# Hybrid block: recurrent and sparse-attention mixers, projection, gated convolutional feed-forward, normalisation

A Trainium2 kernel in Tile, and a series of changes to it. Each change is traced through the code, then its result is given.

The kernel streams the large weight matrices as a list of `parts`: `emit_load` brings a load into a `raw` slot, `emit_split` turns it into `hi` and `lo` F32R tiles, and the tensor engine multiplies those with split activations, mostly from `acts`. Except under `mm_cmp` and `mm_tail`, which use `ps_s`, a group's sum collects in one two-bank `ps_mm` tile, and its `post` function evacuates it when the last k-tile is done. Longer work such as `attention`, `lru`, `recurrence` and `norm_x` is written as generators on lanes, and `run_stream` advances them by a modelled clock `now`, so that their code is emitted between the matmuls. Order on the chip comes from the tracked reads and writes of each tile in emission order, and slots of a tag are handed on when all accessors of the earlier tile are done. The attention and recurrence outputs go through `w_out` into the residual `xr`, which then passes the feed-forward in three pieces and the last normalisation.

## The inputs

The reference program's inputs, by name, type and shape:

~~~text
x: float32 [1, 256, 2048]
g_mix: float32 [1, 2048]
w_in: float32 [1, 2048, 4632]
lru_conv_w: float32 [1, 4, 1024]
lru_conv_b: float32 [1, 1024]
lru_wa: float32 [1, 8, 128, 128]
lru_ba: float32 [1, 1024]
lru_wx: float32 [1, 8, 128, 128]
lru_bx: float32 [1, 1024]
lru_lambda: float32 [1, 1024]
cmp_pe_k: float32 [1, 32, 128]
cmp_w1_k: float32 [1, 4096, 128]
cmp_b1_k: float32 [1, 128]
cmp_w2_k: float32 [1, 128, 128]
cmp_pe_v: float32 [1, 32, 128]
cmp_w1_v: float32 [1, 4096, 128]
cmp_b1_v: float32 [1, 128]
cmp_w2_v: float32 [1, 128, 128]
g_lru_out: float32 [1, 1024]
g_attn_out: float32 [1, 1024]
w_out: float32 [1, 2048, 2048]
g_ffn: float32 [1, 2048]
w_up: float32 [1, 2048, 12288]
ffn_conv_w: float32 [1, 3, 6144]
ffn_conv_b: float32 [1, 6144]
w_down: float32 [1, 6144, 2048]
g_final: float32 [2048]
~~~

## The kernel

This version passes the check below.

~~~python
from collections import deque
from contextlib import ExitStack
import concourse.bass as bass
import concourse.tile as tile
from concourse import mybir
from concourse._compat import with_exitstack
from concourse.masks import make_causal_mask, make_identity
F32 = mybir.dt.float32
F32R = mybir.dt.float32r
AF = mybir.ActivationFunctionType
OP = mybir.AluOpType
AX = mybir.AxisListType
P = 128
S = 256
NB = S // P
D = 2048
KT = D // P
LRU = 1024
HEADS = 8
KVH = 2
GQA = HEADS // KVH
FF = 3 * D
NC = 15
CB = 32
CS = 16
EPS = 1e-6
NEG = -1e30
QSCALE = 128 ** -0.5
LOAD = 2048
PART = 1024
LOOK_LOAD = 5
LOOK_SPLIT = 2
FF_CUT = 3
PACE = 655
TAIL = 8
C_X, C_G, C_Q, C_KC, C_VC, C_KS, C_VS, C_KW, C_VW, C_BG = (
    0, 1024, 2048, 3072, 3328, 3584, 3840, 4096, 4352, 4608)
class Part:
    def __init__(self, load, k0, nk, cols, mm, post):
        self.load, self.k0, self.nk, self.cols = load, k0, nk, cols
        self.mm, self.post, self.pre = mm, post, None
        self.hi = self.lo = None
class Lane:
    def __init__(self):
        self.tasks, self.due = deque(), 0
    def add(self, task):
        self.tasks.append(task)
    def run(self, now):
        while self.tasks and self.due <= now:
            try:
                self.due = max(self.due, now - PACE) + next(self.tasks[0])
            except StopIteration:
                self.tasks.popleft()
    def drain(self):
        for t in self.tasks:
            for _ in t:
                pass
        self.tasks.clear()
@with_exitstack
def hymba_block(ctx, tc, x, g_mix, w_in, lru_conv_w, lru_conv_b, lru_wa, lru_ba, lru_wx, lru_bx, lru_lambda,
                cmp_pe_k, cmp_w1_k, cmp_b1_k, cmp_w2_k, cmp_pe_v, cmp_w1_v, cmp_b1_v, cmp_w2_v,
                g_lru_out, g_attn_out, w_out, g_ffn, w_up, ffn_conv_w, ffn_conv_b, w_down, g_final, out):
    nc = tc.nc
    PSUM = bass.MemoryType.PSUM
    pool = lambda name, bufs=1, **kw: ctx.enter_context(tc.tile_pool(name=name, bufs=bufs, **kw))
    cst = pool("cst")
    resp = pool("res")
    acts = pool("acts", 2 * KT // 4)
    rawp = pool("raw", 3)
    hip = pool("hi", 4)
    lop = pool("lo", 4)
    sm = pool("sm", 2)
    ev = pool("ev", 1)
    ps_mm = pool("ps_mm", 2, space=PSUM)
    ps_s = pool("ps_s", 2, space=PSUM)
    ps_t = pool("ps_t", 2, space=PSUM)
    mm = nc.tensor.matmul
    tt = nc.vector.tensor_tensor
    stt = nc.vector.scalar_tensor_tensor
    ts = nc.vector.tensor_scalar
    act = nc.scalar.activation
    ident = cst.tile([P, P], F32, name="ident")
    make_identity(nc, ident)
    xr = resp.tile([P, NB, D], F32, name="xr")
    x3 = x[0].rearrange("(b p) c -> p b c", p=P)
    def load_x(cg):
        nc.sync.dma_start(xr[:, :, cg * 512:(cg + 1) * 512], x3[:, :, cg * 512:(cg + 1) * 512])
    gm_row = cst.tile([KT, P], F32, name="gm_row")
    load_x(0)
    nc.scalar.dma_start(gm_row, g_mix[0].rearrange("(k p) -> k p", p=P))
    warm = rawp.tile([P, LOAD], F32, name="raw")[:, :256]
    nc.vector.memset(warm, 0.0)
    wps = ps_s.tile([P, 512], F32, name="s")
    for _ in range(4):
        mm(wps[:, :256], lhsT=warm[:, :P], rhs=warm, start=True, stop=True)
    mixctx, cmpctx = ExitStack(), ExitStack()
    mix = mixctx.enter_context(tc.tile_pool(name="mix", bufs=1))
    cmpp = cmpctx.enter_context(tc.tile_pool(name="cmpp", bufs=1))
    rows = cmpp.tile([98, P], F32, name="rows")
    frow = cmpp.tile([96, 2, P], F32, name="frow")
    perow = cmpp.tile([64, P], F32, name="perow")
    r128 = lambda v: v.rearrange("(k p) -> k p", p=P)
    def load_vectors():
        q = nc.gpsimd
        q.dma_start(perow[0:32], cmp_pe_k[0])
        q.dma_start(perow[32:64], cmp_pe_v[0])
        q.dma_start(rows[80:81], cmp_b1_k)
        q.dma_start(rows[81:82], cmp_b1_v)
        q.dma_start(rows[0:32], lru_conv_w[0].rearrange("t (k p) -> (t k) p", p=P))
        for r, v in ((32, lru_conv_b), (40, lru_ba), (48, lru_bx), (56, lru_lambda), (64, g_lru_out), (72, g_attn_out)):
            q.dma_start(rows[r:r + 8], r128(v[0]))
        q.dma_start(rows[82:98], r128(g_ffn[0]))
        q.dma_start(frow[:, 0], ffn_conv_w[0, 0:2].rearrange("t (k p) -> (t k) p", p=P))
        q.dma_start(frow[0:48, 1], r128(ffn_conv_w[0, 2]))
        q.dma_start(frow[48:96, 1], r128(ffn_conv_b[0]))
    load_vectors()
    ones = cst.tile([P, 1], F32, name="ones")
    nc.vector.memset(ones, 1.0)
    cmask = cst.tile([P, P], F32, name="cmask")
    make_causal_mask(nc, cmask, mask_val=NEG)
    cval = cst.tile([P, NB, NC], F32, name="cval")
    cneg = cst.tile([P, NB, NC], F32, name="cneg")
    nc.vector.memset(cval, 1.0)
    for b in range(NB):
        nc.gpsimd.affine_select(cval[:, b], cval[:, b], compare_op=OP.is_ge, fill=0.0, base=b * P - (CB - 1),
                                pattern=[[-CS, NC]], channel_multiplier=1)
    ts(cneg, cval, -1.0, -NEG, op0=OP.add, op1=OP.mult)
    gm = cst.tile([P, KT], F32, name="gm")
    vec = cst.tile([P, 98], F32, name="vec")
    fvec = cst.tile([P, 2, 96], F32, name="fvec")
    pe = cst.tile([P, 64], F32, name="pe")
    cols = lambda dst, src, n: (lambda t: (nc.tensor.transpose(t[:, :n], src, ident[:n, :n]),
                                           nc.vector.tensor_copy(dst, t[:, :n])))(ps_t.tile([P, 512], F32, name="pt"))
    cols(gm, gm_row, KT)
    conv_w = lambda tap, t: vec[:, tap * 8 + t:tap * 8 + t + 1]
    conv_b = lambda t: vec[:, 32 + t:33 + t]
    g_lru = lambda t: vec[:, 64 + t:65 + t]
    g_att = lambda t: vec[:, 72 + t:73 + t]
    g_ff = lambda t: vec[:, 82 + t:83 + t]
    f_w = lambda tap, t: fvec[:, tap // 2, (tap % 2) * 48 + t:(tap % 2) * 48 + t + 1]
    f_b = lambda t: fvec[:, 1, 48 + t:49 + t]
    def inv_sqrt(v, y):
        w = v.shape[-1]
        r = sm.tile([P, w], F32, name="rms_r")
        t = sm.tile([P, w], F32, name="rms_t")
        nc.vector.reciprocal(r, v)
        tc.keep_in_program_order(act(r, r, AF.Sqrt))
        if w == 1:
            stt(t, r, v, r, op0=OP.mult, op1=OP.mult)
        else:
            tt(t, r, r, op=OP.mult)
            tt(t, t, v, op=OP.mult)
        ts(t, t, -0.5, 1.5, op0=OP.mult, op1=OP.add)
        tt(y, r, t, op=OP.mult)
    def inv_rms(total, n, name):
        v = sm.tile(total.shape, F32, name="rms_v")
        y = cst.tile(total.shape, F32, name=name)
        ts(v, total, 1.0 / n, EPS, op0=OP.mult, op1=OP.add)
        inv_sqrt(v, y)
        return y
    def across(rs, name):
        t = ps_t.tile([P, 512], F32, name="pt")
        for b in range(NB):
            mm(t[:, b * P:(b + 1) * P], lhsT=rs[:, b:b + 1].to_broadcast([P, P]), rhs=ident, start=True, stop=True)
        r = cst.tile([P, S], F32, name=name)
        nc.vector.tensor_copy(r, t[:, :S])
        return r
    def over_pair(r):
        return r.unsqueeze(1).to_broadcast([P, 2, S])
    def split_new():
        return acts.tile([P, 4, 2, S], F32R, name="act")
    def scratch_new():
        return split_new().bitcast(F32)
    def two_parts(dst, src, gain=None):
        hi, lo = dst[:, 0], dst[:, 1]
        if gain is None:
            act(hi, src, AF.Copy)
            tt(lo, src, hi.bitcast(F32), op=OP.subtract)
        else:
            act(hi, src, AF.Copy, scale=gain)
            stt(lo, src, gain, hi.bitcast(F32), op0=OP.mult, op1=OP.subtract)
    def transpose_in(cg, g, dst):
        for pair in range(2):
            t = ps_t.tile([P, 512], F32, name="pt")
            for j in range(2):
                c = cg * 512 + (pair * 2 + j) * P
                for b in range(NB):
                    nc.tensor.transpose(t[:, j * S + b * P:j * S + (b + 1) * P], xr[:, b, c:c + P], ident)
            for j in range(2):
                i = pair * 2 + j
                two_parts(dst[:, i], t[:, j * S:(j + 1) * S], g(cg * 4 + i))
    junk = cst.tile([P, 512], mybir.dt.bfloat16, name="junk")
    def squares(dst, cg):
        for b in range(NB):
            tc.keep_in_program_order(
                act(junk, xr[:, b, cg * 512:(cg + 1) * 512], AF.Square, accum_out=dst[:, b, cg:cg + 1]))
    parts = []
    lanes = {n: Lane() for n in ("x", "att", "lru", "gate")}
    def group(w, c0, ncols, kts, mm_fn, post, cuts=None, row0=0):
        part_k = PART // ncols
        load_k = LOAD // ncols // part_k * part_k
        cuts = cuts or [min(load_k, kts - k) for k in range(0, kts, load_k)]
        state, mine = {}, []
        for i, n in enumerate(cuts):
            k = sum(cuts[:i])
            src = w[row0 + k * P:row0 + (k + n) * P, c0:c0 + ncols].rearrange("(k p) c -> p k c", p=P)
            ld = {"src": src, "n": n, "cols": ncols, "k0": k, "tile": None, "room": None}
            for j in range(0, n, part_k):
                m = min(part_k, n - j)
                mine.append(Part(ld, k + j, m, ncols, (mm_fn, state, kts), post if k + j + m == kts else None))
        parts.extend(mine)
        return mine
    def emit_load(ld):
        size = ld["n"] * ld["cols"]
        room, at = ld["room"] or ({}, 0)
        t = room["t"] if at else rawp.tile([P, LOAD], F32, name="raw")
        room["t"] = t
        ld["tile"] = t[:, at:at + size].rearrange("p (k c) -> p k c", k=ld["n"])
        nc.sync.dma_start(ld["tile"], ld["src"])
    def emit_split(p):
        if p.pre:
            p.pre()
        i = p.k0 - p.load["k0"]
        src = p.load["tile"][:, i:i + p.nk].rearrange("p k c -> p (k c)")
        hi = hip.tile([P, PART], F32R, name="hi")
        lo = lop.tile([P, PART], F32R, name="lo")
        n = p.nk * p.cols
        act(hi[:, :n], src, AF.Copy)
        tt(lo[:, :n], src, hi[:, :n].bitcast(F32), op=OP.subtract)
        p.hi = hi[:, :n].rearrange("p (k c) -> p k c", k=p.nk)
        p.lo = lo[:, :n].rearrange("p (k c) -> p k c", k=p.nk)
    def run_stream():
        il = isp = 0
        now = 0
        for i, p in enumerate(parts):
            while il < len(parts) and il <= i + LOOK_LOAD:
                if parts[il].load["tile"] is None:
                    emit_load(parts[il].load)
                if il in on_load:
                    on_load[il]()
                il += 1
            while isp < len(parts) and isp <= i + (1 if i < 9 else LOOK_SPLIT if i < len(parts) - 9 else 3):
                emit_split(parts[isp])
                isp += 1
            fn, state, kts = p.mm
            for j in range(p.nk):
                fn(p, j, p.k0 + j, state, kts)
                now += PACE * p.cols // 256
                if p.post and j == p.nk - 1:
                    p.post(state)
                for lane in lanes.values():
                    lane.run(now)
    on_load = {}
    def mm_weights_still_plain(src):
        def fn(p, j, k, st, kts):
            if k == 0:
                st["ps"] = ps_mm.tile([P, 2, 512], F32, name="mm")
            a = src(k)
            for m in range(2):
                o = st["ps"][:, m, :S]
                wh, wl = p.hi[:, j, m * P:(m + 1) * P], p.lo[:, j, m * P:(m + 1) * P]
                mm(o, lhsT=wh, rhs=a[:, 0], start=k == 0, stop=False)
                mm(o, lhsT=wh, rhs=a[:, 1], start=False, stop=False)
                mm(o, lhsT=wl, rhs=a[:, 0], start=False, stop=k == kts - 1)
        return fn
    def mm_weights_still(src):
        def fn(p, j, k, st, kts):
            if k == 0:
                st["ps"] = ps_mm.tile([P, 2, 512], F32, name="mm")
            a = src(k)
            last = k == kts - 1
            for m in range(2):
                o = st["ps"][:, m]
                wh, wl = p.hi[:, j, m * P:(m + 1) * P], p.lo[:, j, m * P:(m + 1) * P]
                both = lambda: mm(o, lhsT=wh, rhs=a.rearrange("p a s -> p (a s)"), start=k == 0, stop=last)
                if not last:
                    both()
                mm(o[:, S:], lhsT=wl, rhs=a[:, 0], start=False, stop=False)
                if last:
                    both()
        return fn
    def halves(dst, ps):
        t = ev.tile([P, 2, S], F32, name="ev")
        nc.scalar.copy(t, ps[:, :, S:])
        tt(dst, ps[:, :, :S], t, op=OP.add)
    def normed(a, rs):
        nc.gpsimd.tensor_tensor(a, a, over_pair(shared[rs]), op=OP.mult)
    def mm_weights_move(src):
        def fn(p, j, k, st, kts):
            if k == 0:
                st["ps"] = ps_mm.tile([P, 2, 512], F32, name="mm")
            for b in range(NB):
                moving(st["ps"][:, b, :p.cols], src(k), b, p, j, k, kts)
        return fn
    def moving(o, a, b, p, j, k, kts, keep=lambda ins: ins):
        h, l = a[:, 0, b * P:(b + 1) * P], a[:, 1, b * P:(b + 1) * P]
        keep(mm(o, lhsT=h, rhs=p.hi[:, j], start=k == 0, stop=False))
        mm(o, lhsT=h, rhs=p.lo[:, j], start=False, stop=False)
        mm(o, lhsT=l, rhs=p.hi[:, j], start=False, stop=k == kts - 1)
    xT = []
    xss = cst.tile([P, NB, 4], F32, name="xss")
    shared = {}
    def ready_x(cg):
        xT.append(split_new())
        transpose_in(cg, lambda k: gm[:, k:k + 1], xT[cg])
    def norm_x():
        for cg in range(4):
            squares(xss, cg)
            yield 2000
        cols(pe, perow, 64)
        cols(vec, rows, 98)
        cols(fvec[:, 0], frow[:, 0], 96)
        cols(fvec[:, 1], frow[:, 1], 96)
        tot = sm.tile([P, NB], F32, name="tot")
        nc.vector.tensor_reduce(tot, xss, axis=AX.X, op=OP.add)
        shared["rs"] = inv_rms(tot, D, "rs")
        yield 3000
        shared["rsb"] = across(shared["rs"], "rsb")
        rsq = cst.tile([P, S], F32, name="rsbq")
        nc.vector.tensor_scalar_mul(rsq, shared["rsb"], QSCALE)
        shared["rsbq"] = rsq
        rsh = cst.tile([P, NB], F32, name="rsh")
        nc.vector.tensor_scalar_mul(rsh, shared["rs"], 0.5)
        shared["rsh"] = rsh
        blocks(0)
        yield 1000
        blocks(1)
    tiles_of = lambda src: (lambda k: src[k // 4][:, k % 4])
    still_x, move_x = mm_weights_still_plain(tiles_of(xT)), mm_weights_move(tiles_of(xT))
    kcat = mix.tile([P, KVH, 2, S], F32, name="kcat")
    vnat = [mix.tile([P, NB, 2, 256], F32R, name=f"vnat{i}") for i in range(2)]
    qT = mix.tile([P, HEADS, S], F32, name="qT")
    gates = mix.tile([P, NB, 24], F32, name="gates")
    kcmp = mix.tile([P, KVH * NC], F32, name="kcmp")
    vcmp = [mix.tile([NC, KVH, P], F32R, name=f"vcmp{i}") for i in range(2)]
    kvc = cmpp.tile([P, 2, KVH, S], F32, name="kvc")
    w2 = cmpp.tile([P, 2, P], F32, name="w2")
    kbs = [cmpp.tile([P, CB, 2, KVH * NC], F32R, name=f"kbs{i}") for i in range(2)]
    NST = 4 * KVH * NC
    def post_cmp_in(which):
        def post(st):
            nc.vector.tensor_copy(kvc[:, which], st["ps"][:, :, :S])
        return post
    def blocks(which):
        nc.gpsimd.tensor_tensor(kvc[:, which], kvc[:, which], over_pair(shared["rsb"]), op=OP.mult)
        src = kvc[:, which].rearrange("p v (n l) -> p l v n", l=CS)
        kb = cmpp.tile([P, CB, KVH * NC], F32, name="kb")
        dst = kb.rearrange("p l (v n) -> p l v n", v=KVH)
        for half in range(2):
            for v in range(KVH):
                off = pe[:, which * CB + half * CS:which * CB + (half + 1) * CS]
                nc.gpsimd.tensor_tensor(dst[:, half * CS:(half + 1) * CS, v], src[:, :, v, half:half + NC],
                                        off.unsqueeze(2).to_broadcast([P, CS, NC]), op=OP.add)
        act(kbs[which][:, :, 0], kb, AF.Copy)
        tt(kbs[which][:, :, 1], kb, kbs[which][:, :, 0].bitcast(F32), op=OP.subtract)
    def mm_cmp(which):
        def fn(p, j, k, st, kts):
            if k % 2:
                return
            if k == 0:
                st["ps"] = ps_s.tile([P, 512], F32, name="s")
            o = st["ps"][:NST, :2 * P]
            w = kbs[which][:, k:k + 2].rearrange("p l a n -> p (l a n)")
            for m, src in enumerate((p.hi, p.lo)):
                mm(o, lhsT=w, rhs=src[:, j:j + 2].rearrange("p k c -> p (k c)"), start=k == 0 and m == 0,
                   stop=k == kts - 2 and m == 1)
        return fn
    def post_cmp(which):
        n = KVH * NC
        def post(st):
            lanes["x"].add(finish_cmp(st["ps"]))
        def finish_cmp(ps):
            ho = cmpp.tile([NST, 2 * P], F32, name="ho")
            nc.vector.tensor_copy(ho, ps[:NST, :2 * P])
            yield 2000
            t = ps_t.tile([P, 512], F32, name="pt")
            nc.tensor.transpose(t[:, :NST], ho[:, P:], ident[:NST, :NST])
            nc.tensor.transpose(t[:, :NST // 2], ho[:NST // 2, :P], ident[:NST // 2, :NST // 2])
            h = cmpp.tile([P, n], F32, name="h")
            nc.vector.tensor_reduce(h, t[:, :NST].rearrange("p (a n) -> p n a", a=4), axis=AX.X, op=OP.add)
            hT = cmpp.tile([P, n], F32, name="hT")
            act(hT, h, AF.Gelu_apprx_tanh, bias=vec[:, 80 + which:81 + which])
            yield 4000
            t = ps_t.tile([P, 512], F32, name="pt")
            if which == 0:
                mm(t[:, :n], lhsT=w2[:, 0], rhs=hT, start=True, stop=True)
                nc.vector.tensor_copy(kcmp, t[:, :n])
            else:
                for v in range(KVH):
                    o = t[:NC, v * P:(v + 1) * P]
                    mm(o, lhsT=hT[:, v * NC:(v + 1) * NC], rhs=w2[:, 1], start=True, stop=True)
                src = t[:NC, :KVH * P].rearrange("p (v d) -> p v d", v=KVH)
                act(vcmp[0], src, AF.Copy)
                tt(vcmp[1], src, vcmp[0].bitcast(F32), op=OP.subtract)
                cmpctx.close()
                open_mixers()
        return post
    def post_keys(br):
        def post(st):
            tt(kcat[:, :, br], st["ps"][:, :, :S], over_pair(shared["rsb"]), op=OP.mult)
        return post
    ready = set()
    def post_values(br):
        def post(st):
            ready.add(br)
            for b in range(NB):
                src, rs = st["ps"][:, b, :256], shared["rs"][:, b:b + 1]
                act(vnat[0][:, b, br], src, AF.Copy, scale=rs)
                stt(vnat[1][:, b, br], src, rs, vnat[0][:, b, br].bitcast(F32), op0=OP.mult, op1=OP.subtract)
            if br == 1:
                for b in range(NB):
                    act(gates[:, b], st["ps"][:, b, 256:280], AF.Tanh, scale=shared["rsh"][:, b:b + 1])
                ts(gates, gates, 0.5, 0.5, op0=OP.mult, op1=OP.add)
        return post
    def post_q(i):
        def post(st):
            tt(qT[:, 2 * i:2 * i + 2], st["ps"][:, :, :S], over_pair(shared["rsbq"]), op=OP.mult)
            if i % 2 == 1:
                yA.append(split_new())
                for b in range(NB):
                    lanes["att"].add(attention(i // 2, b))
        return post
    yA, yL = [], []
    att_sq = cst.tile([P, S], F32, name="att_sq")
    late = {}
    def open_mixers():
        late["at"] = mixctx.enter_context(tc.tile_pool(name="at", bufs=1))
        late["lr"] = mixctx.enter_context(tc.tile_pool(name="lr", bufs=1))
        lam = vec[:, 56:64]
        t = [sm.tile([P, 8], F32, name=f"sp{i}") for i in range(4)]
        sp = cst.tile([P, 8], F32, name="sp")
        stt(t[0], lam, -1.0, lam, op0=OP.mult, op1=OP.max)
        act(t[0], t[0], AF.Exp, scale=-1.0)
        ts(t[1], t[0], 2.0, None, op0=OP.add)
        nc.vector.reciprocal(t[1], t[1])
        tt(t[1], t[0], t[1], op=OP.mult)
        tt(t[2], t[1], t[1], op=OP.mult)
        ts(t[3], t[2], 1.0 / 17, None, op0=OP.mult)
        for n in (15, 13, 11, 9, 7, 5, 3):
            stt(t[3], t[3], 1.0 / n, t[2], op0=OP.add, op1=OP.mult)
        stt(t[3], t[3], 1.0, t[1], op0=OP.add, op1=OP.mult)
        ts(t[0], lam, -1.0, 0.0, op0=OP.mult, op1=OP.max)
        stt(sp, t[3], 2.0, t[0], op0=OP.mult, op1=OP.add)
        late["sp2"] = cst.tile([P, 8], F32, name="sp2")
        late["sp4n"] = cst.tile([P, 8], F32, name="sp4n")
        late["vh"] = cst.tile([P, 16], F32, name="vh")
        nc.vector.tensor_scalar_mul(late["sp2"], sp, 2.0)
        nc.vector.tensor_scalar_mul(late["sp4n"], sp, -4.0)
        nc.vector.tensor_scalar_mul(late["vh"], vec[:, 40:56], 0.5)
    def attention(g, b):
        while "at" not in late:
            yield PACE
        at = late["at"]
        nk = b + 1
        qs = slice(b * P, (b + 1) * P)
        nm = sm.tile([P, GQA, 2], F32, name="nm")
        tot = sm.tile([P, GQA, 3], F32, name="at_tot")
        cf = sm.tile([P, GQA, 3], F32, name="cf")
        c = ps_s.tile([P, 512], F32, name="s")
        c4 = c[:, :GQA * 16].rearrange("p (h n) -> p h n", h=GQA)[:, :, :NC]
        for h in range(GQA):
            mm(c4[:, h], lhsT=qT[:, g * GQA + h, qs], rhs=kcmp[:, g * NC:(g + 1) * NC], start=True, stop=True)
        pc = at.tile([P, GQA, NC], F32, name="pc")
        cm = sm.tile([P, GQA], F32, name="cm")
        tt(pc, c4, cneg[:, b].unsqueeze(1).to_broadcast([P, GQA, NC]), op=OP.add)
        nc.vector.tensor_reduce(cm, pc, axis=AX.X, op=OP.max)
        tt(pc, pc, cm.unsqueeze(2).to_broadcast([P, GQA, NC]), op=OP.subtract)
        act(pc, pc, AF.Exp)
        nc.vector.tensor_reduce(tot[:, :, 0], pc, axis=AX.X, op=OP.add)
        tt(pc, pc, cval[:, b].unsqueeze(1).to_broadcast([P, GQA, NC]), op=OP.mult)
        yield 700
        w = nk * P
        hpb = 2 // nk
        pr = at.tile([P, GQA, 2, S], F32, name="pr")
        for h0 in range(0, GQA, hpb):
            s = ps_s.tile([P, 512], F32, name="s")
            s4 = s.rearrange("p (h r k) -> p h r k", h=hpb, r=2)
            for i in range(hpb):
                mm(s4[:, i], lhsT=qT[:, g * GQA + h0 + i, qs], rhs=kcat[:, g, :, :w], start=True, stop=True)
            diag = s4[:, :, :, w - P:].rearrange("p h r k -> p (h r) k")
            tt(diag, diag, cmask.unsqueeze(1).to_broadcast([P, hpb * 2, P]), op=OP.add)
            nc.vector.tensor_reduce(nm[:, h0:h0 + hpb], s4, axis=AX.X, op=OP.max, negate=True)
            for i in range(hpb):
                for r in range(2):
                    act(pr[:, h0 + i, r, :w], s4[:, i, r], AF.Exp, bias=nm[:, h0 + i, r:r + 1],
                        accum_out=tot[:, h0 + i, r + 1:r + 2])
            yield 1400
        yield 1000
        nc.vector.reciprocal(cf, tot)
        tt(cf, cf, gates[:, b, g * GQA * 3:(g + 1) * GQA * 3].rearrange("p (h r) -> p h r", r=3), op=OP.mult)
        tt(pc, pc, cf[:, :, 0:1].to_broadcast([P, GQA, NC]), op=OP.mult)
        for r in range(2):
            for h in range(GQA):
                (nc.gpsimd.tensor_scalar if r else ts)(pr[:, h, r, :w], pr[:, h, r, :w], cf[:, h, r + 1:r + 2], None, op0=OP.mult)
            yield 1500
        while len(ready) < 2:
            yield PACE
        o = ps_s.tile([P, 512], F32, name="s")
        steps = [(r, k) for r in range(2) for k in range(nk)] + [None]
        before = None
        def weigh(job, first, last):
            kp, p, v = job
            mm(o, lhsT=v[0], rhs=p[0][:kp], start=first, stop=False)
            mm(o, lhsT=v[0], rhs=p[1][:kp], start=False, stop=False)
            mm(o, lhsT=v[1], rhs=p[0][:kp], start=False, stop=last)
        for n, step in enumerate(steps):
            t = ps_t.tile([P, 512], F32, name="pt")
            kp = P if step else NC
            for h in range(GQA):
                src = pr[:, h, step[0], step[1] * P:(step[1] + 1) * P] if step else pc[:, h]
                nc.tensor.transpose(t[:kp, h * P:(h + 1) * P], src, ident)
            pT = [at.tile([P, 512], F32R, name=f"pT{n % 2}{i}") for i in range(2)]
            act(pT[0][:kp], t[:kp], AF.Copy)
            tt(pT[1][:kp], t[:kp], pT[0][:kp].bitcast(F32), op=OP.subtract)
            if before:
                weigh(before, n == 1, False)
            before = kp, pT, [v[:, step[1], step[0], g * P:(g + 1) * P] if step else c[:, g] for v, c in zip(vnat, vcmp)]
            yield 2000
        weigh(before, False, True)
        yield 900
        sq = at.tile([P, 512], F32R, name="pT00").bitcast(F32)
        act(sq, o, AF.Square)
        for h in range(GQA):
            two_parts(yA[g][:, h, :, qs], o[:, h * P:(h + 1) * P], g_att(g * GQA + h))
        nc.gpsimd.tensor_tensor(sq[:, :256], sq[:, :256], sq[:, 256:], op=OP.add)
        nc.gpsimd.tensor_tensor(sq[:, :P], sq[:, :P], sq[:, P:256], op=OP.add)
        if g == 0:
            nc.gpsimd.tensor_copy(att_sq[:, qs], sq[:, :P])
        else:
            nc.gpsimd.tensor_tensor(att_sq[:, qs], att_sq[:, qs], sq[:, :P], op=OP.add)
        yield 1500
        if g == 1 and b == NB - 1:
            yield 5000
            shared["rsA"] = channel_rms(att_sq, "rsA")
    def channel_rms(sq, name):
        t = ps_t.tile([P, 512], F32, name="pt")
        for b in range(NB):
            mm(t[:, b:b + 1], lhsT=sq[:, b * P:(b + 1) * P], rhs=ones, start=True, stop=True)
        tot = sm.tile([P, NB], F32, name="tot")
        nc.vector.tensor_copy(tot, t[:, :NB])
        return inv_rms(tot, LRU, name)
    lru_sq = cst.tile([P, S], F32, name="lru_sq")
    halfway = []
    gated = []
    def post_lru_x(i):
        def post(st):
            xp = late["lr"].tile([P, 2, S + 3], F32, name="xp")
            nc.gpsimd.memset(xp[:, :, 0:3], 0.0)
            tt(xp[:, :, 3:], st["ps"][:, :, :S], over_pair(shared["rsb"]), op=OP.mult)
            lanes["lru"].add(lru(i, xp))
        return post
    def lru(i, xp):
        lr = late["lr"]
        if i % 2 == 0:
            halfway.append(scratch_new())
        mine = halfway[i // 2][:, (i % 2) * 2:(i % 2) * 2 + 2]
        q, iu = mine[:, :, 0], mine[:, :, 1]
        u = lr.tile([P, 2, S], F32, name="u")
        u2 = [lr.tile([P, 2, S], F32R, name=f"u{n}") for n in range(2)]
        e = lr.tile([P, 2, S], F32, name=f"gt{i}")
        r = q
        wg2 = [lr.tile([P, 2, 2, P], F32R, name=f"wg{n}") for n in range(2)]
        wg = q.rearrange("p j (h e) -> p j h e", h=2)
        nc.gpsimd.dma_start(wg[:, 0], lru_wa[0, 2 * i:2 * i + 2].rearrange("h p e -> p h e"))
        nc.gpsimd.dma_start(wg[:, 1], lru_wx[0, 2 * i:2 * i + 2].rearrange("h p e -> p h e"))
        act(wg2[0], wg, AF.Copy)
        tt(wg2[1], wg, wg2[0].bitcast(F32), op=OP.subtract)
        for m in range(2):
            t = 2 * i + m
            nc.gpsimd.tensor_scalar(u[:, m], xp[:, m, 0:S], conv_w(0, t), conv_b(t), op0=OP.mult, op1=OP.add)
            for tap in range(1, 4):
                stt(u[:, m], xp[:, m, tap:tap + S], conv_w(tap, t), u[:, m], op0=OP.mult, op1=OP.add)
            act(u2[0][:, m], u[:, m], AF.Copy)
            tt(u2[1][:, m], u[:, m], u2[0][:, m].bitcast(F32), op=OP.subtract)
            yield 1500
        yield 700
        for m in range(2):
            t = 2 * i + m
            gp = ps_t.tile([P, 512], F32, name="pt")
            for j in range(2):
                o = gp[:, j * S:(j + 1) * S]
                mm(o, lhsT=wg2[0][:, j, m], rhs=u2[0][:, m], start=True, stop=False)
                mm(o, lhsT=wg2[0][:, j, m], rhs=u2[1][:, m], start=False, stop=False)
                mm(o, lhsT=wg2[1][:, j, m], rhs=u2[0][:, m], start=False, stop=True)
            act(r[:, m], gp[:, :S], AF.Tanh, scale=0.5, bias=late["vh"][:, t:t + 1])
            act(iu[:, m], gp[:, S:], AF.Tanh, scale=0.5, bias=late["vh"][:, 8 + t:9 + t])
            act(e[:, m], r[:, m], AF.Exp, scale=late["sp4n"][:, t:t + 1], bias=late["sp4n"][:, t:t + 1])
            act(r[:, m], r[:, m], AF.Tanh, scale=late["sp2"][:, t:t + 1], bias=late["sp2"][:, t:t + 1])
            yield 1300
        stt(q, e, 1.0, r, op0=OP.add, op1=OP.mult)
        stt(iu, iu, 1.0, u, op0=OP.add, op1=OP.mult)
        yield 1300
    def post_lru_g(i):
        def post(st):
            gt = late["lr"].tile([P, 2, S], F32, name=f"gt{i}")
            tt(gt, st["ps"][:, :, :S], over_pair(shared["rsb"]), op=OP.mult)
            gated.append(gt)
            if i == 3:
                lanes["lru"].add(recurrence())
        return post
    def recurrence():
        room = scratch_new()
        ms = [room[:, :, h] for h in range(2)]
        for m, w in zip(ms, halfway):
            stt(m, w[:, :, 0], 2.0, w[:, :, 0], op0=OP.subtract, op1=OP.mult)
            nc.gpsimd.tensor_scalar(w[:, :, 0], w[:, :, 0], -1.0, 1.0, op0=OP.mult, op1=OP.add)
        yield 2600
        for m in ms:
            act(m, m, AF.Sqrt, scale=-0.25)
        yield 1500
        for m, w in zip(ms, halfway):
            tt(w[:, :, 1], w[:, :, 1], m, op=OP.mult)
            yield 1500
            for j in range(4):
                nc.vector.tensor_tensor_scan(m[:, j], w[:, j, 0], w[:, j, 1], 0.0, op0=OP.mult, op1=OP.add)
            yield 2000
        for gt in gated:
            act(gt, gt, AF.Gelu_apprx_tanh)
        yield 2000
        for i, gt in enumerate(gated):
            tt(gt, gt, ms[i // 2][:, (i % 2) * 2:(i % 2) * 2 + 2], op=OP.mult)
            if i % 2 == 0:
                yL.append(split_new())
            for m in range(2):
                two_parts(yL[i // 2][:, (i % 2) * 2 + m], gt[:, m], g_lru(2 * i + m))
            yield 1500
            for m in range(2):
                if i == 0 and m == 0:
                    nc.gpsimd.tensor_tensor(lru_sq, gt[:, 0], gt[:, 0], op=OP.mult)
                else:
                    nc.gpsimd.tensor_tensor(gt[:, m], gt[:, m], gt[:, m], op=OP.mult)
                    nc.gpsimd.tensor_tensor(lru_sq, lru_sq, gt[:, m], op=OP.add)
            yield 1000
        yield 5000
        shared["rsL"] = channel_rms(lru_sq, "rsL")
    hT = []
    hss = cst.tile([P, NB, 4], F32, name="hss")
    def post_out(kind, cg):
        def post(st):
            if cg == 0 and kind == 1:
                for lane in lanes.values():
                    lane.drain()
                mixctx.close()
            sl = slice(cg * 512, (cg + 1) * 512)
            for b in range(NB):
                stt(xr[:, b, sl], st["ps"][:, b], shared["rsL" if kind else "rsA"][:, b:b + 1], xr[:, b, sl], op0=OP.mult, op1=OP.add)
            if kind == 1:
                hT.append(split_new())
                transpose_in(cg, g_ff, hT[cg])
                squares(hss, cg)
                if cg == 3:
                    tot = sm.tile([P, NB], F32, name="tot")
                    nc.vector.tensor_reduce(tot, hss, axis=AX.X, op=OP.add)
                    shared["rsb2"] = across(inv_rms(tot, D, "rs2"), "rsb2")
                    late["ff"] = ctx.enter_context(tc.tile_pool(name="ff", bufs=2))
                    late["gf"] = pool("tail").tile([P, D], F32, name="gf")
                    nc.gpsimd.dma_start(late["gf"], bass.AP(tensor=g_final.tensor, offset=g_final.offset, ap=[[0, P], [1, D]]))
        return post
    FT = FF // P // FF_CUT
    aT = []
    fss = cst.tile([P, NB, 4], F32, name="fss")
    def post_up_u(t0):
        def post(st):
            ff = late["ff"]
            up = ff.tile([P, 2, S + 2], F32, name="up")
            cv = ff.tile([P, 2, S], F32, name="cv")
            nc.gpsimd.memset(up[:, :, 0:2], 0.0)
            halves(up[:, :, 2:], st["ps"])
            normed(up[:, :, 2:], "rsb2")
            for m in range(2):
                t = t0 + m
                ts(cv[:, m], up[:, m, 0:S], f_w(0, t), None, op0=OP.mult)
                stt(cv[:, m], up[:, m, 1:1 + S], f_w(1, t), cv[:, m], op0=OP.mult, op1=OP.add)
                stt(cv[:, m], up[:, m, 2:2 + S], f_w(2, t), cv[:, m], op0=OP.mult, op1=OP.add)
                act(cv[:, m], cv[:, m], AF.Gelu_apprx_tanh, bias=f_b(t))
            normed(cv, "rsb2")
            late["cv"] = cv
        return post
    def post_up_v(t0):
        def post(st):
            cv = late["cv"]
            i = t0 % FT
            if i % 4 == 0:
                aT.append(split_new())
            v = late["ff"].tile([P, 2, S], F32, name="v")
            halves(v, st["ps"])
            tt(v, v, cv, op=OP.mult)
            two_parts(aT[t0 // 4][:, i % 4:i % 4 + 2].rearrange("p k a s -> p a k s"), v)
        return post
    def post_down(piece, cg):
        sl = slice(cg * 512, (cg + 1) * 512)
        def post(st):
            tt(xr[:, :, sl], st["ps"], xr[:, :, sl], op=OP.add)
            if piece == FF_CUT - 1:
                squares(fss, cg)
                for b in range(NB):
                    nc.gpsimd.tensor_tensor(xr[:, b, sl], xr[:, b, sl], late["gf"][:, sl], op=OP.mult)
                if cg == 2:
                    nc.vector.tensor_reduce(fpre, fss[:, :, :3], axis=AX.X, op=OP.add)
                    ts(fpre, fpre, 1.0 / D, EPS, op0=OP.mult, op1=OP.add)
                    act(junk[:, 0:1], ones, AF.Sqrt)
        return post
    fpre = cst.tile([P, NB], F32, name="fpre")
    def mm_tail(p, j, k, st, kts):
        if k == 0:
            st["ps"] = [ps_s.tile([P, 512], F32, name="s") for _ in range(NB)]
            st["rest"] = []
        rest = k >= kts - TAIL
        def one(b, p, j, k):
            moving(st["ps"][b], last_act(k), b, p, j, k, kts, tc.keep_in_program_order)
        one(0, p, j, k)
        if rest:
            st["rest"].append((p, j, k))
        else:
            one(1, p, j, k)
        if k == kts - 1:
            finish(0, st)
            for q in st["rest"]:
                one(1, *q)
            finish(1, st)
    def finish(b, st):
        sl = slice(3 * 512, 4 * 512)
        h = xr[:, b, sl]
        v = sm.tile([P, 1], F32, name="fin_v")
        rs = sm.tile([P, 1], F32, name="fin_rs")
        tt(h, st["ps"][b], h, op=OP.add)
        act(junk, h, AF.Square, accum_out=fss[:, b, 3:4])
        ts(v, fss[:, b, 3:4], 1.0 / D, fpre[:, b:b + 1], op0=OP.mult, op1=OP.add)
        inv_sqrt(v, rs)
        o3 = out[0].rearrange("(b p) c -> p b c", p=P)
        act(xr[:, b, 0:512], xr[:, b, 0:512], AF.Copy, scale=rs)
        nc.vector.tensor_scalar_mul(xr[:, b, 512:1024], xr[:, b, 512:1024], rs)
        nc.sync.dma_start(o3[:, b, 0:1024], xr[:, b, 0:1024])
        act(xr[:, b, 1024:1536], xr[:, b, 1024:1536], AF.Copy, scale=rs)
        stt(h, h, rs, late["gf"][:, sl], op0=OP.mult, op1=OP.mult)
        nc.scalar.dma_start(o3[:, b, 1024:], xr[:, b, 1024:])
    wi, wo, wu, wd = w_in[0], w_out[0], w_up[0], w_down[0]
    def by_turns(a, b):
        n = len(parts) - len(a) - len(b)
        parts[n:] = [p for pair in zip(a, b) for p in pair]
        for p, q in zip(parts[n::2], parts[n + 1::2]):
            room = {}
            p.load["room"], q.load["room"] = (room, 0), (room, p.nk * p.cols)
    halves_of = [4] * (KT // 4)
    gk = group(wi, C_KC, 256, KT, still_x, post_cmp_in(0), cuts=[2, 2, 4, 4, 4])
    gv = group(wi, C_VC, 256, KT, still_x, post_cmp_in(1), cuts=halves_of)
    by_turns(gk[1:], gv)
    for cg in range(4):
        gk[cg + (cg > 0)].pre = lambda cg=cg: ready_x(cg)
    group(wi, C_KS, 256, KT, still_x, post_keys(0))
    with_cmp = lambda g, w, which: by_turns(g, group(w[0], 0, P, CB, mm_cmp(which), post_cmp(which), cuts=[8] * (CB // 8)))
    with_cmp(group(wi, C_KW, 256, KT, still_x, post_keys(1), cuts=halves_of), cmp_w1_k, 0)
    still_q = lambda i, cuts=None: group(wi, C_Q + i * 256, 256, KT, still_x, post_q(i), cuts=cuts)
    with_cmp(still_q(0, halves_of), cmp_w1_v, 1)
    group(wi, C_VW, 280, KT, move_x, post_values(1))
    still_q(1)
    group(wi, C_VS, 256, KT, move_x, post_values(0))
    still_q(2)
    still_q(3)
    for i in range(4):
        group(wi, C_X + i * 256, 256, KT, still_x, post_lru_x(i))
    for i in range(4):
        group(wi, C_G + i * 256, 256, KT, still_x, post_lru_g(i))
    for kind, src, row0 in ((0, yA, LRU), (1, yL, 0)):
        for cg in range(4):
            group(wo, cg * 512, 512, LRU // P, mm_weights_move(tiles_of(src)), post_out(kind, cg), row0=row0)
    still_h = mm_weights_still(tiles_of(hT))
    for piece in range(FF_CUT):
        for t0 in range(piece * FT, (piece + 1) * FT, 2):
            group(wu, t0 * P, 256, KT, still_h, post_up_u(t0))
            group(wu, FF + t0 * P, 256, KT, still_h, post_up_v(t0))
        last_act = lambda k, base=piece * FT // 4: aT[base + k // 4][:, k % 4]
        for cg in range(4):
            end = piece == FF_CUT - 1 and cg == 3
            group(wd, cg * 512, 512, FT, mm_tail if end else mm_weights_move(last_act),
                  None if end else post_down(piece, cg), row0=piece * FT * P)
    for cg in range(1, 4):
        on_load[2 * cg] = lambda cg=cg: load_x(cg)
    on_load[0] = lambda: lanes["x"].add(norm_x())
    lanes["x"].due = 6 * 4 * PACE
    w2_load = lambda: [nc.gpsimd.dma_start(w2[:, i], w[0]) for i, w in enumerate((cmp_w2_k, cmp_w2_v))]
    on_load[9] = w2_load
    run_stream()
_INS = ['x', 'g_mix', 'w_in', 'lru_conv_w', 'lru_conv_b', 'lru_wa', 'lru_ba', 'lru_wx', 'lru_bx', 'lru_lambda',
        'cmp_pe_k', 'cmp_w1_k', 'cmp_b1_k', 'cmp_w2_k', 'cmp_pe_v', 'cmp_w1_v', 'cmp_b1_v', 'cmp_w2_v',
        'g_lru_out', 'g_attn_out', 'w_out', 'g_ffn', 'w_up', 'ffn_conv_w', 'ffn_conv_b', 'w_down', 'g_final']
_OUTS = [((1, S, D), 'float32')]
def kernel(**inputs):
    import numpy as _np
    import concourse.bacc as _bacc
    from concourse.bass_utils import run_bass_kernel_spmd as _run
    nc = _bacc.Bacc("TRN2", target_bir_lowering=False, num_devices=1)
    arrays, args = {}, []
    for name in _INS:
        a = _np.ascontiguousarray(inputs[name])
        arrays[f"in_{name}_dram"] = a
        args.append(nc.dram_tensor(f"in_{name}_dram", a.shape, mybir.dt.from_np(a.dtype), kind="ExternalInput").ap())
    for i, (shape, dtype) in enumerate(_OUTS):
        args.append(nc.dram_tensor(f"out_{i}_dram", shape, mybir.dt.from_np(_np.dtype(dtype)), kind="ExternalOutput").ap())
    with tile.TileContext(nc, schedule_with_timeline_sim=True) as tc:
        hymba_block(tc, *args)
    r = _run(nc, [arrays], core_ids=[0])
    return r.results[0]["out_0_dram"]
~~~

## The check

Each version is built for the chip and then run in the instruction-level simulator with its race detector on. The run must end, and the outputs must be finite and agree with the reference within bounds. A version can fail by a data race (a PSUM bank conflict among them), a semaphore race, a deadlock, NaN or inf, wrong values, a read of memory that it has not written, or a refusal by the build. The simulator fills memory that was never written with NaN and refuses most reads of bytes that still belong to an earlier tile. Tile gives a tile its slot at its first write; tiles of one tag take their slots in the order in which the code first writes them, while other ready work may be reordered; a deadlock over slots is found when the kernel is built.

## Change 1, to the kernel above

~~~diff
--- before.py
+++ after.py
@@ -144,7 +144,7 @@
         r = sm.tile([P, w], F32, name="rms_r")
         t = sm.tile([P, w], F32, name="rms_t")
         nc.vector.reciprocal(r, v)
-        tc.keep_in_program_order(act(r, r, AF.Sqrt))
+        act(r, r, AF.Sqrt)
         if w == 1:
             stt(t, r, v, r, op0=OP.mult, op1=OP.mult)
         else:
@@ -555,33 +555,22 @@
             halfway.append(scratch_new())
         mine = halfway[i // 2][:, (i % 2) * 2:(i % 2) * 2 + 2]
         q, iu = mine[:, :, 0], mine[:, :, 1]
-        u = lr.tile([P, 2, S], F32, name="u")
-        u2 = [lr.tile([P, 2, S], F32R, name=f"u{n}") for n in range(2)]
-        e = lr.tile([P, 2, S], F32, name=f"gt{i}")
-        r = q
-        wg2 = [lr.tile([P, 2, 2, P], F32R, name=f"wg{n}") for n in range(2)]
-        wg = q.rearrange("p j (h e) -> p j h e", h=2)
+        u, r, e = (lr.tile([P, 2, S], F32, name=n) for n in ("u", "r", "e"))
+        wg = lr.tile([P, 2, 2, P], F32, name="wg")
         nc.gpsimd.dma_start(wg[:, 0], lru_wa[0, 2 * i:2 * i + 2].rearrange("h p e -> p h e"))
         nc.gpsimd.dma_start(wg[:, 1], lru_wx[0, 2 * i:2 * i + 2].rearrange("h p e -> p h e"))
-        act(wg2[0], wg, AF.Copy)
-        tt(wg2[1], wg, wg2[0].bitcast(F32), op=OP.subtract)
         for m in range(2):
             t = 2 * i + m
             nc.gpsimd.tensor_scalar(u[:, m], xp[:, m, 0:S], conv_w(0, t), conv_b(t), op0=OP.mult, op1=OP.add)
             for tap in range(1, 4):
                 stt(u[:, m], xp[:, m, tap:tap + S], conv_w(tap, t), u[:, m], op0=OP.mult, op1=OP.add)
-            act(u2[0][:, m], u[:, m], AF.Copy)
-            tt(u2[1][:, m], u[:, m], u2[0][:, m].bitcast(F32), op=OP.subtract)
             yield 1500
         yield 700
         for m in range(2):
             t = 2 * i + m
             gp = ps_t.tile([P, 512], F32, name="pt")
             for j in range(2):
-                o = gp[:, j * S:(j + 1) * S]
-                mm(o, lhsT=wg2[0][:, j, m], rhs=u2[0][:, m], start=True, stop=False)
-                mm(o, lhsT=wg2[0][:, j, m], rhs=u2[1][:, m], start=False, stop=False)
-                mm(o, lhsT=wg2[1][:, j, m], rhs=u2[0][:, m], start=False, stop=True)
+                mm(gp[:, j * S:(j + 1) * S], lhsT=wg[:, j, m], rhs=u[:, m], start=True, stop=True)
             act(r[:, m], gp[:, :S], AF.Tanh, scale=0.5, bias=late["vh"][:, t:t + 1])
             act(iu[:, m], gp[:, S:], AF.Tanh, scale=0.5, bias=late["vh"][:, 8 + t:9 + t])
             act(e[:, m], r[:, m], AF.Exp, scale=late["sp4n"][:, t:t + 1], bias=late["sp4n"][:, t:t + 1])
~~~

The change has `lru` multiply plain F32 `wg` and `u` in one matmul per gate instead of three on split parts, gives `r`, `e` and `wg` tiles of their own, and drops the program-order pin on the `Sqrt` in `inv_sqrt`. Two things are to be checked: whether the `lr` slots of `u`, `r`, `e` and `wg` free up in first-write order, and whether `inv_sqrt` stays correctly ordered by data dependencies alone.

`u`, `r`, `e` and `wg` have one slot each in `lr` and are drawn once per `i`. The gate matmuls are the last readers of `wg`; `stt(q, e, 1.0, r, op0=OP.add, op1=OP.mult)` is the last of `e` and `r`, and the `stt` on `iu` the last of `u`. The four generators queue on `lanes["lru"]`, where `Lane.run` advances only `self.tasks[0]`, so all readers for one `i` are emitted before the first write for the next, and each slot frees in turn. As `wg` and `r` are separate tiles, the Tanh into `r[:, 0]` leaves the weights for `m` = 1 alone. The pool loses `u0`, `u1`, `wg0`, `wg1` (8 KiB per partition) and gains `r`, `e`, `wg` (6 KiB).

In `inv_sqrt`, `nc.vector.reciprocal(r, v)` writes `r`, `act(r, r, AF.Sqrt)` reads and rewrites it, and both branches of `if w == 1:` then read it. Each step consumes bytes of the step before, so the tracked dependencies wait from vector to scalar and back. Another place on the scalar queue changes time, not values.

Verdict: it passes the check.

Result: the version passed the check.

## Change 2, on top of change 1

~~~diff
--- before.py
+++ after.py
@@ -31,7 +31,7 @@
 LOOK_LOAD = 5
 LOOK_SPLIT = 2
 FF_CUT = 3
-PACE = 655
+TILE_NS = 655
 TAIL = 8
 C_X, C_G, C_Q, C_KC, C_VC, C_KS, C_VS, C_KW, C_VW, C_BG = (
     0, 1024, 2048, 3072, 3328, 3584, 3840, 4096, 4352, 4608)
@@ -48,7 +48,7 @@
     def run(self, now):
         while self.tasks and self.due <= now:
             try:
-                self.due = max(self.due, now - PACE) + next(self.tasks[0])
+                self.due = max(self.due, now - TILE_NS) + next(self.tasks[0])
             except StopIteration:
                 self.tasks.popleft()
     def drain(self):
@@ -91,7 +91,7 @@
     warm = rawp.tile([P, LOAD], F32, name="raw")[:, :256]
     nc.vector.memset(warm, 0.0)
     wps = ps_s.tile([P, 512], F32, name="s")
-    for _ in range(4):
+    for _ in range(6):
         mm(wps[:, :256], lhsT=warm[:, :P], rhs=warm, start=True, stop=True)
     mixctx, cmpctx = ExitStack(), ExitStack()
     mix = mixctx.enter_context(tc.tile_pool(name="mix", bufs=1))
@@ -192,8 +192,7 @@
     junk = cst.tile([P, 512], mybir.dt.bfloat16, name="junk")
     def squares(dst, cg):
         for b in range(NB):
-            tc.keep_in_program_order(
-                act(junk, xr[:, b, cg * 512:(cg + 1) * 512], AF.Square, accum_out=dst[:, b, cg:cg + 1]))
+            act(junk, xr[:, b, cg * 512:(cg + 1) * 512], AF.Square, accum_out=dst[:, b, cg:cg + 1])
     parts = []
     lanes = {n: Lane() for n in ("x", "att", "lru", "gate")}
     def group(w, c0, ncols, kts, mm_fn, post, cuts=None, row0=0):
@@ -245,7 +244,7 @@
             fn, state, kts = p.mm
             for j in range(p.nk):
                 fn(p, j, p.k0 + j, state, kts)
-                now += PACE * p.cols // 256
+                now += TILE_NS * p.cols // 256
                 if p.post and j == p.nk - 1:
                     p.post(state)
                 for lane in lanes.values():
@@ -449,7 +448,7 @@
         nc.vector.tensor_scalar_mul(late["vh"], vec[:, 40:56], 0.5)
     def attention(g, b):
         while "at" not in late:
-            yield PACE
+            yield TILE_NS
         at = late["at"]
         nk = b + 1
         qs = slice(b * P, (b + 1) * P)
@@ -491,10 +490,8 @@
         tt(pc, pc, cf[:, :, 0:1].to_broadcast([P, GQA, NC]), op=OP.mult)
         for r in range(2):
             for h in range(GQA):
-                (nc.gpsimd.tensor_scalar if r else ts)(pr[:, h, r, :w], pr[:, h, r, :w], cf[:, h, r + 1:r + 2], None, op0=OP.mult)
+                ts(pr[:, h, r, :w], pr[:, h, r, :w], cf[:, h, r + 1:r + 2], None, op0=OP.mult)
             yield 1500
-        while len(ready) < 2:
-            yield PACE
         o = ps_s.tile([P, 512], F32, name="s")
         steps = [(r, k) for r in range(2) for k in range(nk)] + [None]
         before = None
@@ -727,20 +724,23 @@
     def by_turns(a, b):
         n = len(parts) - len(a) - len(b)
         parts[n:] = [p for pair in zip(a, b) for p in pair]
-        for p, q in zip(parts[n::2], parts[n + 1::2]):
-            room = {}
-            p.load["room"], q.load["room"] = (room, 0), (room, p.nk * p.cols)
-    halves_of = [4] * (KT // 4)
     gk = group(wi, C_KC, 256, KT, still_x, post_cmp_in(0), cuts=[2, 2, 4, 4, 4])
-    gv = group(wi, C_VC, 256, KT, still_x, post_cmp_in(1), cuts=halves_of)
+    gv = group(wi, C_VC, 256, KT, still_x, post_cmp_in(1), cuts=[4, 4, 4, 4])
     by_turns(gk[1:], gv)
     for cg in range(4):
         gk[cg + (cg > 0)].pre = lambda cg=cg: ready_x(cg)
+    at = 0
+    for p in parts:
+        at = at if at % LOAD else 0
+        if not at:
+            room = {}
+        p.load["room"] = (room, at)
+        at += p.nk * p.cols
     group(wi, C_KS, 256, KT, still_x, post_keys(0))
-    with_cmp = lambda g, w, which: by_turns(g, group(w[0], 0, P, CB, mm_cmp(which), post_cmp(which), cuts=[8] * (CB // 8)))
-    with_cmp(group(wi, C_KW, 256, KT, still_x, post_keys(1), cuts=halves_of), cmp_w1_k, 0)
-    still_q = lambda i, cuts=None: group(wi, C_Q + i * 256, 256, KT, still_x, post_q(i), cuts=cuts)
-    with_cmp(still_q(0, halves_of), cmp_w1_v, 1)
+    by_turns(group(wi, C_KW, 256, KT, still_x, post_keys(1)),
+             group(cmp_w1_k[0], 0, P, CB, mm_cmp(0), post_cmp(0)))
+    still_q = lambda i: group(wi, C_Q + i * 256, 256, KT, still_x, post_q(i))
+    by_turns(still_q(0), group(cmp_w1_v[0], 0, P, CB, mm_cmp(1), post_cmp(1)))
     group(wi, C_VW, 280, KT, move_x, post_values(1))
     still_q(1)
     group(wi, C_VS, 256, KT, move_x, post_values(0))
@@ -766,7 +766,7 @@
     for cg in range(1, 4):
         on_load[2 * cg] = lambda cg=cg: load_x(cg)
     on_load[0] = lambda: lanes["x"].add(norm_x())
-    lanes["x"].due = 6 * 4 * PACE
+    lanes["x"].due = 6 * 4 * TILE_NS
     w2_load = lambda: [nc.gpsimd.dma_start(w2[:, i], w[0]) for i, w in enumerate((cmp_w2_k, cmp_w2_v))]
     on_load[9] = w2_load
     run_stream()
~~~

The change renames `PACE`, lengthens the warm-up, unpins `squares`, moves the second scaling of `pr` to the vector engine, removes the wait on `ready`, and regroups the loads that share `raw` tiles. Two things are to be checked: whether both branches of `vnat` are written before `weigh` reads them, and whether the `room` offsets and interleaved loads keep each `raw` slot valid until its last `emit_split`.

`vnat[...][:, b, 0]` is written by `post_values(0)` when the `C_VS` group ends, 16 k-tiles of 655 after `post_q(1)`, at +10480. `post_q(1)` queues `attention(0, 0)`, and the lane starts it in the same tick. `late["at"]` exists, since `open_mixers` follows about 6000 after `post_cmp(1)`, inside the `C_VW` group. For `b` = 0 the yields before the second transpose step are 700, 1400, 1400, 1000, 1500, 1500 and 2000, in all 9500. The first counts from `now - TILE_NS`, so the step is due at +8845 and runs at tick 14, +9170. There `weigh(before, n == 1, False)` handles step (0, 0) and reads `vnat[0][:, 0, 0, 0:128]`.

That read is emitted two ticks before the writes, so it has no earlier write to wait for. The tile has a slot from `post_values(1)`, but these bytes are unwritten.

The `room` offsets hold: sizes 512, 512, 1024, then pairs of 1024, fill each 2048-wide `raw` tile exactly, and a tile is released after its last split. The unwritten `vnat` read decides.

Verdict: it reads memory that it has not written, or goes out of bounds.

Result: the version read memory that it had not written, or went out of bounds.

~~~text
RuntimeError: Attempt to read data for sbuf tensor vnat0_153 (id: 24) accessed memory that's uninitialized
~~~

## Change 3, to the kernel above

~~~diff
--- before.py
+++ after.py
@@ -330,6 +330,8 @@
     kcat = mix.tile([P, KVH, 2, S], F32, name="kcat")
     vnat = [mix.tile([P, NB, 2, 256], F32R, name=f"vnat{i}") for i in range(2)]
     qT = mix.tile([P, HEADS, S], F32, name="qT")
+    kcat2 = [mix.tile([P, KVH, 2, S], F32R, name=f"kcat{i}") for i in range(2)]
+    qT2 = [mix.tile([P, HEADS, S], F32R, name=f"qT{i}") for i in range(2)]
     gates = mix.tile([P, NB, 24], F32, name="gates")
     kcmp = mix.tile([P, KVH * NC], F32, name="kcmp")
     vcmp = [mix.tile([NC, KVH, P], F32R, name=f"vcmp{i}") for i in range(2)]
@@ -395,9 +397,14 @@
                 cmpctx.close()
                 open_mixers()
         return post
+    def in_parts(dst, src):
+        act(dst[0], src, AF.Copy)
+        nc.gpsimd.tensor_tensor(dst[1], src, dst[0].bitcast(F32), op=OP.subtract)
     def post_keys(br):
         def post(st):
-            tt(kcat[:, :, br], st["ps"][:, :, :S], over_pair(shared["rsb"]), op=OP.mult)
+            k = kcat[:, :, br]
+            tt(k, st["ps"][:, :, :S], over_pair(shared["rsb"]), op=OP.mult)
+            in_parts([d[:, :, br] for d in kcat2], k)
         return post
     ready = set()
     def post_values(br):
@@ -414,7 +421,9 @@
         return post
     def post_q(i):
         def post(st):
-            tt(qT[:, 2 * i:2 * i + 2], st["ps"][:, :, :S], over_pair(shared["rsbq"]), op=OP.mult)
+            q = qT[:, 2 * i:2 * i + 2]
+            tt(q, st["ps"][:, :, :S], over_pair(shared["rsbq"]), op=OP.mult)
+            in_parts([d[:, 2 * i:2 * i + 2] for d in qT2], q)
             if i % 2 == 1:
                 yA.append(split_new())
                 for b in range(NB):
@@ -476,7 +485,8 @@
             s = ps_s.tile([P, 512], F32, name="s")
             s4 = s.rearrange("p (h r k) -> p h r k", h=hpb, r=2)
             for i in range(hpb):
-                mm(s4[:, i], lhsT=qT[:, g * GQA + h0 + i, qs], rhs=kcat[:, g, :, :w], start=True, stop=True)
+                for n, (a, c) in enumerate(((0, 0), (0, 1), (1, 0))):
+                    mm(s4[:, i], lhsT=qT2[a][:, g * GQA + h0 + i, qs], rhs=kcat2[c][:, g, :, :w], start=n == 0, stop=n == 2)
             diag = s4[:, :, :, w - P:].rearrange("p h r k -> p (h r) k")
             tt(diag, diag, cmask.unsqueeze(1).to_broadcast([P, hpb * 2, P]), op=OP.add)
             nc.vector.tensor_reduce(nm[:, h0:h0 + hpb], s4, axis=AX.X, op=OP.max, negate=True)
@@ -556,15 +566,14 @@
         mine = halfway[i // 2][:, (i % 2) * 2:(i % 2) * 2 + 2]
         q, iu = mine[:, :, 0], mine[:, :, 1]
         u = lr.tile([P, 2, S], F32, name="u")
-        u2 = [lr.tile([P, 2, S], F32R, name=f"u{n}") for n in range(2)]
-        e = lr.tile([P, 2, S], F32, name=f"gt{i}")
-        r = q
+        u2 = [lr.tile([P, 2, S], F32R, name=n) for n in ("r", "e")]
+        r, e = (t.bitcast(F32) for t in u2)
         wg2 = [lr.tile([P, 2, 2, P], F32R, name=f"wg{n}") for n in range(2)]
-        wg = q.rearrange("p j (h e) -> p j h e", h=2)
+        wg = lr.tile([P, 2, 2, P], F32, name="wg")
         nc.gpsimd.dma_start(wg[:, 0], lru_wa[0, 2 * i:2 * i + 2].rearrange("h p e -> p h e"))
         nc.gpsimd.dma_start(wg[:, 1], lru_wx[0, 2 * i:2 * i + 2].rearrange("h p e -> p h e"))
         act(wg2[0], wg, AF.Copy)
-        tt(wg2[1], wg, wg2[0].bitcast(F32), op=OP.subtract)
+        nc.gpsimd.tensor_tensor(wg2[1], wg, wg2[0].bitcast(F32), op=OP.subtract)
         for m in range(2):
             t = 2 * i + m
             nc.gpsimd.tensor_scalar(u[:, m], xp[:, m, 0:S], conv_w(0, t), conv_b(t), op0=OP.mult, op1=OP.add)
~~~

The change adds split copies `kcat2` and `qT2` and scores with three matmuls on them, and in `lru` makes `r` and `e` views of `u2` and gives `wg` its own tile. Two things are to be checked: whether all pools open together still fit in SBUF with the added tiles, and whether `r` and `e` overwrite `u2` only after the gate matmuls have read it.

`cmpp` opens while `cst`, `res`, `acts`, `raw`, `hi`, `lo`, `sm`, `ev` and `mix` are open. Per partition, `cst` takes about 9.7 KiB, `xr` 16, the eight `act` slots 64, `raw` 24, `hi` and `lo` 16 each, `sm` 1 and `ev` 2: about 148.7 KiB. `mix` took 22.3 KiB; the two `kcat2` tiles of 4 KiB and the two `qT2` tiles of 8 KiB add 24 and make it 46.3. The Trainium skill's page "SBUF — State Buffer" leaves about 208 KiB usable, so some 13 KiB remain. `cmpp` needs 27: `kbs` 15, `kvc` 4, `kb` 3.75, and 4.25 for the rest. It does not fit.

`at` (16.25 KiB) and `lr` (22 KiB) would not fit either, but `open_mixers` opens them only after `cmpctx.close()`, so `cmpp` is met first.

The second place holds. The matmuls for `m` read `u2[0][:, m]` and `u2[1][:, m]` before the activations write `r[:, m]` and `e[:, m]` over them, and the other `m` uses the other half. The build stops at the pool all the same.

Verdict: the build refuses it.

Result: the version was refused by the build.

~~~text
ValueError: Not enough space for pool "cmpp" with 27 kb per partition, max_allocated=0 in MemoryType.SB. There was 12.84375 kb per partition left
  Pool allocated at kernel.py:98
  line 810, in kernel: hymba_block(tc, *args)
~~~

## Change 4, on top of change 1

~~~diff
--- before.py
+++ after.py
@@ -31,7 +31,7 @@
 LOOK_LOAD = 5
 LOOK_SPLIT = 2
 FF_CUT = 3
-PACE = 655
+TILE_NS = 655
 TAIL = 8
 C_X, C_G, C_Q, C_KC, C_VC, C_KS, C_VS, C_KW, C_VW, C_BG = (
     0, 1024, 2048, 3072, 3328, 3584, 3840, 4096, 4352, 4608)
@@ -48,7 +48,7 @@
     def run(self, now):
         while self.tasks and self.due <= now:
             try:
-                self.due = max(self.due, now - PACE) + next(self.tasks[0])
+                self.due = max(self.due, now - TILE_NS) + next(self.tasks[0])
             except StopIteration:
                 self.tasks.popleft()
     def drain(self):
@@ -91,7 +91,7 @@
     warm = rawp.tile([P, LOAD], F32, name="raw")[:, :256]
     nc.vector.memset(warm, 0.0)
     wps = ps_s.tile([P, 512], F32, name="s")
-    for _ in range(4):
+    for _ in range(6):
         mm(wps[:, :256], lhsT=warm[:, :P], rhs=warm, start=True, stop=True)
     mixctx, cmpctx = ExitStack(), ExitStack()
     mix = mixctx.enter_context(tc.tile_pool(name="mix", bufs=1))
@@ -192,8 +192,7 @@
     junk = cst.tile([P, 512], mybir.dt.bfloat16, name="junk")
     def squares(dst, cg):
         for b in range(NB):
-            tc.keep_in_program_order(
-                act(junk, xr[:, b, cg * 512:(cg + 1) * 512], AF.Square, accum_out=dst[:, b, cg:cg + 1]))
+            act(junk, xr[:, b, cg * 512:(cg + 1) * 512], AF.Square, accum_out=dst[:, b, cg:cg + 1])
     parts = []
     lanes = {n: Lane() for n in ("x", "att", "lru", "gate")}
     def group(w, c0, ncols, kts, mm_fn, post, cuts=None, row0=0):
@@ -245,7 +244,7 @@
             fn, state, kts = p.mm
             for j in range(p.nk):
                 fn(p, j, p.k0 + j, state, kts)
-                now += PACE * p.cols // 256
+                now += TILE_NS * p.cols // 256
                 if p.post and j == p.nk - 1:
                     p.post(state)
                 for lane in lanes.values():
@@ -449,7 +448,7 @@
         nc.vector.tensor_scalar_mul(late["vh"], vec[:, 40:56], 0.5)
     def attention(g, b):
         while "at" not in late:
-            yield PACE
+            yield TILE_NS
         at = late["at"]
         nk = b + 1
         qs = slice(b * P, (b + 1) * P)
@@ -494,7 +493,7 @@
                 (nc.gpsimd.tensor_scalar if r else ts)(pr[:, h, r, :w], pr[:, h, r, :w], cf[:, h, r + 1:r + 2], None, op0=OP.mult)
             yield 1500
         while len(ready) < 2:
-            yield PACE
+            yield TILE_NS
         o = ps_s.tile([P, 512], F32, name="s")
         steps = [(r, k) for r in range(2) for k in range(nk)] + [None]
         before = None
@@ -766,7 +765,7 @@
     for cg in range(1, 4):
         on_load[2 * cg] = lambda cg=cg: load_x(cg)
     on_load[0] = lambda: lanes["x"].add(norm_x())
-    lanes["x"].due = 6 * 4 * PACE
+    lanes["x"].due = 6 * 4 * TILE_NS
     w2_load = lambda: [nc.gpsimd.dma_start(w2[:, i], w[0]) for i, w in enumerate((cmp_w2_k, cmp_w2_v))]
     on_load[9] = w2_load
     run_stream()
~~~

The change renames `PACE` to `TILE_NS`, raises the warm-up matmuls from four to six, and removes the program-order pin from the `Square` activations in `squares`. Two things are to be checked: whether every use of the old name is replaced with the same value, and whether the `squares` activations, sharing `junk`, still read `xr` and fill `xss`, `hss` and `fss` in the order their neighbours need.

`PACE` stood in its definition and five uses: `Lane.run`, the `now +=` line of `run_stream`, two yields of `attention`, and `lanes["x"].due`. The diff turns all six into `TILE_NS` with the same 655, so `norm_x` still comes due at 15720 and every lane keeps its times. The two added warm-up matmuls read the zeroed `warm` and rewrite `wps[:, :256]` with `start=True`; the slots of both tiles free after the sixth.

Each activation in `squares` reads one slice of `xr`, writes all of `junk` and puts its sum into its own element `dst[:, b, cg:cg + 1]`. The shared `junk` is a write-after-write dependency that keeps successive squares in emission order. The `xr` slice is written earlier by `load_x`, by the `stt` of `post_out` or by the `tt` of `post_down`, and a later writer, such as the multiplication by `late["gf"]`, must wait for the read. The reductions of `xss`, `hss` and `fss[:, :, :3]` read the elements after they are written. These tracked edges give every order that the values depend on; what the pin held beyond that is a place on the scalar queue, which changes time only.

Verdict: it passes the check.

Result: the version passed the check.

## Change 5, on top of change 4

~~~diff
--- before.py
+++ after.py
@@ -581,7 +581,8 @@
     def post_lru_g(i):
         def post(st):
             gt = late["lr"].tile([P, 2, S], F32, name=f"gt{i}")
-            tt(gt, st["ps"][:, :, :S], over_pair(shared["rsb"]), op=OP.mult)
+            halves(gt, st["ps"])
+            normed(gt, "rsb")
             gated.append(gt)
             if i == 3:
                 lanes["lru"].add(recurrence())
@@ -726,25 +727,26 @@
     def by_turns(a, b):
         n = len(parts) - len(a) - len(b)
         parts[n:] = [p for pair in zip(a, b) for p in pair]
-        for p, q in zip(parts[n::2], parts[n + 1::2]):
-            room = {}
-            p.load["room"], q.load["room"] = (room, 0), (room, p.nk * p.cols)
-    halves_of = [4] * (KT // 4)
     gk = group(wi, C_KC, 256, KT, still_x, post_cmp_in(0), cuts=[2, 2, 4, 4, 4])
-    gv = group(wi, C_VC, 256, KT, still_x, post_cmp_in(1), cuts=halves_of)
+    gv = group(wi, C_VC, 256, KT, still_x, post_cmp_in(1), cuts=[4, 4, 4, 4])
     by_turns(gk[1:], gv)
     for cg in range(4):
         gk[cg + (cg > 0)].pre = lambda cg=cg: ready_x(cg)
+    at = 0
+    for p in parts:
+        at = at if at % LOAD else 0
+        if not at:
+            room = {}
+        p.load["room"] = (room, at)
+        at += p.nk * p.cols
     group(wi, C_KS, 256, KT, still_x, post_keys(0))
-    with_cmp = lambda g, w, which: by_turns(g, group(w[0], 0, P, CB, mm_cmp(which), post_cmp(which), cuts=[8] * (CB // 8)))
-    with_cmp(group(wi, C_KW, 256, KT, still_x, post_keys(1), cuts=halves_of), cmp_w1_k, 0)
-    still_q = lambda i, cuts=None: group(wi, C_Q + i * 256, 256, KT, still_x, post_q(i), cuts=cuts)
-    with_cmp(still_q(0, halves_of), cmp_w1_v, 1)
+    by_turns(group(wi, C_KW, 256, KT, still_x, post_keys(1)),
+             group(cmp_w1_k[0], 0, P, CB, mm_cmp(0), post_cmp(0)))
+    by_turns(group(wi, C_VS, 256, KT, move_x, post_values(0)),
+             group(cmp_w1_v[0], 0, P, CB, mm_cmp(1), post_cmp(1)))
     group(wi, C_VW, 280, KT, move_x, post_values(1))
-    still_q(1)
-    group(wi, C_VS, 256, KT, move_x, post_values(0))
-    still_q(2)
-    still_q(3)
+    for i in range(4):
+        group(wi, C_Q + i * 256, 256, KT, still_x, post_q(i))
     for i in range(4):
         group(wi, C_X + i * 256, 256, KT, still_x, post_lru_x(i))
     for i in range(4):
~~~

The change has `post_lru_g` build `gt` with `halves` and `normed`, regroups the loads that share `raw` tiles, and moves the `C_VS` group ahead of `C_VW` and the query groups. Two things are to be checked: whether the matmuls of `still_x` write every column of `st["ps"]` that `halves` reads, and whether each `raw` slot stays valid until its last `emit_split` under the new `room` assignment.

`still_x` is `mm_weights_still_plain(tiles_of(xT))`. It takes a new `[P, 2, 512]` `mm` tile at `k == 0`, and all three of its matmuls write `o = st["ps"][:, m, :S]`, columns 0 to 255 of bank `m`. Over 16 k-tiles and both `m`, columns 256 to 511 receive nothing. `post_lru_g` now calls `halves(gt, st["ps"])`, whose first instruction is `nc.scalar.copy(t, ps[:, :, S:])`: 256 columns in each of the two banks, exactly the half left out.

The first `C_G` group, `i` = 0, therefore ends in a read of unwritten PSUM. `halves` suits `mm_weights_still`, whose matmul fills all 512 columns; here the full three-term sum already sits in the first 256. On a chip the copy would add leftover PSUM contents to every gate value.

The `raw` side holds. The loop over `parts` gives offsets 0, 512, 1024 for the first three loads and 0, 1024 for each later pair, all within 2048, and a slot is released only after every `emit_split` reading it. The PSUM read alone breaks the version.

Verdict: it reads memory that it has not written, or goes out of bounds.

Result: the version read memory that it had not written, or went out of bounds.

~~~text
RuntimeError: Attempt to read data for psum tensor mm_2655 (id: 72) accessed memory that's uninitialized
~~~
